# A change to a kernel

A Trainium2 kernel in raw Bass. Each change is traced through the code before it is run; then its result is given, and at the end why.

## The inputs

From the reference program:

~~~python
D_MODEL = 1024
BATCH = 1
SEQ = 1024
DEPTH = 1
DEC_BATCH = 1
DEC_SEQ = 512
PAST_LEN = 128
D_FF = 2816
N_HEADS_A = 8
N_KV_A = 2
HEAD_DIM_A = 64
GROUP_A = N_HEADS_A // N_KV_A
WINDOW = 128
BLOCK = 128
N_HEADS_B = 8
Q_LORA = 256
KV_LORA = 128
NOPE_B = 64
ROPE_B = 32
QK_DIM_B = NOPE_B + ROPE_B
V_DIM_B = 64
ROPE_THETA = 10000.0
EPS = 1e-6
A_Q = N_HEADS_A * HEAD_DIM_A
A_KV = N_KV_A * HEAD_DIM_A
IN_WIDTH = A_Q + 2 * A_KV + Q_LORA + KV_LORA + ROPE_B
MIX_WIDTH = N_HEADS_A * HEAD_DIM_A + N_HEADS_B * V_DIM_B
N_MOD = 9
kernel_name = "hymba_swa_mla_macaron_adaln_encoder"
_drawn_inputs = setup_inputs
def setup_inputs(seed: int = 0) -> dict:
    key = jax.random.key(seed)
    ks = jax.random.split(key, 32)
    f32 = jnp.float32
    def nrm(k, shape, std):
        return jax.random.normal(k, shape, f32) * std
    def gain(k, dim):
        return 1.0 + 0.02 * jax.random.normal(k, (DEPTH, dim), f32)
    L = DEPTH
    return {
        "x_prompt": nrm(ks[0], (BATCH, SEQ, D_MODEL), 1.0),
        "x_sample": nrm(ks[1], (DEC_BATCH, DEC_SEQ, D_MODEL), 1.0),
        "c_prompt": nrm(ks[2], (BATCH, D_MODEL), 1.0),
        "c_sample": nrm(ks[3], (DEC_BATCH, D_MODEL), 1.0),
        "ada_w": nrm(ks[4], (L, D_MODEL, N_MOD * D_MODEL), D_MODEL ** -0.5),
        "ada_b": nrm(ks[5], (L, N_MOD * D_MODEL), 0.02),
        "ffn1_norm": gain(ks[6], D_MODEL),
        "ffn1_wg": nrm(ks[7], (L, D_MODEL, D_FF), D_MODEL ** -0.5),
        "ffn1_wu": nrm(ks[8], (L, D_MODEL, D_FF), D_MODEL ** -0.5),
        "ffn1_wd": nrm(ks[9], (L, D_FF, D_MODEL), D_FF ** -0.5),
        "mix_norm": gain(ks[10], D_MODEL),
        "w_in": nrm(ks[11], (L, D_MODEL, IN_WIDTH), D_MODEL ** -0.5),
        "swa_q_norm": gain(ks[12], HEAD_DIM_A),
        "swa_k_norm": gain(ks[13], HEAD_DIM_A),
        "swa_sink": nrm(ks[14], (L, N_HEADS_A), 0.5),
        "mla_q_lora_norm": gain(ks[15], Q_LORA),
        "mla_w_uq": nrm(ks[16], (L, Q_LORA, N_HEADS_B * QK_DIM_B), Q_LORA ** -0.5),
        "mla_kv_lora_norm": gain(ks[17], KV_LORA),
        "mla_w_ukv": nrm(ks[18], (L, KV_LORA, N_HEADS_B * (NOPE_B + V_DIM_B)), KV_LORA ** -0.5),
        "mla_q_norm": gain(ks[19], QK_DIM_B),
        "mla_k_norm": gain(ks[20], QK_DIM_B),
        "w_out": nrm(ks[21], (L, MIX_WIDTH, D_MODEL), MIX_WIDTH ** -0.5),
        "ffn2_norm": gain(ks[22], D_MODEL),
        "ffn2_wg": nrm(ks[23], (L, D_MODEL, D_FF), D_MODEL ** -0.5),
        "ffn2_wu": nrm(ks[24], (L, D_MODEL, D_FF), D_MODEL ** -0.5),
        "ffn2_wd": nrm(ks[25], (L, D_FF, D_MODEL), D_FF ** -0.5),
        "final_norm": gain(ks[26], D_MODEL),
    }
def setup_inputs(seed=0):
    import zlib
    import numpy as np
    out = dict(_drawn_inputs(seed))
    spreads = {}
    factors = {'ffn1_norm': 6.682,
     'mix_norm': 8.0,
     'swa_q_norm': 8.0,
     'swa_k_norm': 8.0,
     'swa_sink': 8.0,
     'mla_q_lora_norm': 8.0,
     'mla_kv_lora_norm': 8.0,
     'mla_q_norm': 8.0,
     'mla_k_norm': 8.0,
     'ffn2_norm': 7.522,
     'final_norm': 2.823}
    for name, (base, spread) in spreads.items():
        noise = np.random.default_rng([zlib.crc32(name.encode()), seed]).standard_normal(out[name].shape)
        drawn = base * np.exp(spread * noise) if base else spread * noise
        out[name] = __import__('jax').numpy.asarray(drawn.astype(out[name].dtype))
    for name, factor in factors.items():
        out[name] = (out[name] * factor).astype(out[name].dtype)
    return out
~~~

## The kernel

This version passes the check below. Parts that the changes do not touch are left out, as marked.

~~~python
from contextlib import ExitStack
import concourse.bass as bass
import numpy as np
from concourse import mybir
F32 = mybir.dt.float32
F32R = mybir.dt.float32r
BF16 = mybir.dt.bfloat16
ALU = mybir.AluOpType
ACT = mybir.ActivationFunctionType
AX_X = mybir.AxisListType.X
P = 128
D = 1024
KD = D // P
S_PROMPT, S_SAMPLE = 1024, 512
TOK = S_PROMPT + S_SAMPLE
CH = 512
NCH = TOK // CH
NT = TOK // P
TPC = CH // P
F = 2816
FT = F // P
N_MOD = 9
NJ = N_MOD * KD
# ... lines 24 to 26 left out
QKB = NOPE + ROPE
QL, KVL = 256, 128
W_IN = HA * DA + 2 * KVA * DA + QL + KVL + ROPE
SH1, SC1, G1, SH2, SC2, G2, SH3, SC3, G3 = range(N_MOD)
# ... lines 31 to 33 left out
ROW_QN = ROW_KVL + 1
ROW_KN = ROW_QN + 1
ROW_C = ROW_KN + 1
NROW = ROW_C + 2 * KD
QR, PR, MR = 4, 3, 5
AR = 3
# ... lines 40 to 46 stand in the diff
            return ctx.enter_context(nc.semaphore(name))
        def sb(scope, name, shape, dt=F32):
            return scope.enter_context(nc.sbuf_tensor(name, shape, dt))
        PS = ctx.enter_context(nc.psum_tensor("PS", [P, 8, 512], F32))
        ident = sb(ctx, "ident", [P, P])
        ones = sb(ctx, "ones", [P, P])
        eps_col = sb(ctx, "eps_col", [P, 3])
        par = sb(ctx, "par", [P, NROW])
        mod = sb(ctx, "mod", [P, NJ, NCH])
        by_block = mod[:, :, :].rearrange("p (b r k) c -> p b r k c", b=3, r=3)
        hscale, hgate = by_block[:, :, 1, :, :], by_block[:, :, 2, :, :]
        silu_c = sb(ctx, "silu_c", [P, KD, 2])
        XT = sb(ctx, "XT", [P, KD, TOK])
        def placed(offset, items):
            with ExitStack() as e:
                if offset:
                    e.enter_context(nc.sbuf_tensor(f"pad_{items[0][0]}", [P, offset // 4], F32))
                return [e.enter_context(nc.sbuf_tensor(name, shape, dt)) for name, shape, dt in items]
        HW = 2 * KD * TOK * 4
        s0 = ExitStack()
        ada_w_sb = sb(s0, "ada_w_sb", [P, 2, KD, NCH, CH])
        s0.close()
        sH = ExitStack()
        H_hi = sb(sH, "H_hi", [P, KD, TOK], F32R)
        H_lo = sb(sH, "H_lo", [P, KD, TOK], F32R)
        s1 = ExitStack()
        XR = 4
        x_in = sb(s1, "x_in", [P, XR, D])
        s1.close()
        sW = ExitStack()
        W_hi = sb(sW, "W_hi", [P, 3, KD * P], F32R)
        W_lo = sb(sW, "W_lo", [P, 3, KD * P], F32R)
# ... lines 79 to 91 stand in the diff
        hid_g = sb(s3t, "hid_g", [P, 2, TOK])
        s3t.close()
        hid_lo = sb(s3, "hid_lo", [P, 2, TOK], F32R)
        s3.close()
        sW.close()
        sA = ExitStack()
        q_ring = sb(sA, "q_ring", [P, QR, 2, CH], F32R)
# ... lines 99 to 101 left out
        probs = sb(sA, "probs", [P, PR, CH])
        acc = sb(sA, "acc", [P, 2, CH])
        o_sb = sb(sA, "o_sb", [P, 2 * CH])
# ... lines 105 to 111 left out
        sA.close()
        sH.close()
        sS = ExitStack()
# ... lines 115 to 119 left out
        sS.close()
        uq_hi, uq_lo, ukv_hi, ukv_lo, win_hi, win_lo = placed(0, [
            ("uq_hi", [P, 2, HB * QKB], F32R), ("uq_lo", [P, 2, HB * QKB], F32R),
            ("ukv_hi", [P, HB * (NOPE + VB)], F32R), ("ukv_lo", [P, HB * (NOPE + VB)], F32R),
            ("win_hi", [P, KD, W_IN], F32R), ("win_lo", [P, KD, W_IN], F32R)])
        uq_in, = placed(6144, [("uq_in", [P, 2, HB * QKB], F32)])
        ukv_in, = placed(16384, [("ukv_in", [P, HB * (NOPE + VB)], F32)])
# ... lines 127 to 132 stand in the diff
        hn, qT_st, ht_hi, kT_st = placed(HW, [
            ("hn", [P, KD, P], F32), ("qT_st", [QKB, 2, HB, P], F32R), ("ht_hi", [P, KD, P], F32R),
            ("kT_st", [QKB, 2, HB, P], F32R)])
        rstd_m, gw_a, gw_b, rope_in, ropeb_in, tab_a, tab_bk, tab_bq, cT_hi, cT_lo = placed(HW + 24576, [
# ... lines 137 to 140 left out
        z_sb, z_sq, sw_hl, qb_sb, kb_sb, vb_sb, ht_lo = placed(HW + 37888, [
# ... lines 142 to 145 left out
        x_sqm, = placed(HW + 37888, [("x_sqm", [P, 2, 2, TOK], F32)])
# ... lines 147 to 178 left out
        ada_used, ada_kept, ada_turned = sem("ada_used"), sem("ada_kept"), sem("ada_turned")
# ... lines 180 to 184 left out
        mod_ready = sem("mod_ready")
        sq_ready = sem("sq_ready")
        sq_used = sem("sq_used")
        sq_paired = sem("sq_paired")
# ... lines 189 to 194 stand in the diff
        w_hi_ready = sem("w_hi_ready")
        w_ready = sem("w_ready")
        ffn_steps = sem("ffn_steps")
        silu_done = sem("silu_done")
        prod_done = sem("prod_done")
        hid_hi_done = sem("hid_hi_done")
# ... lines 201 to 261 left out
        block = ctx.enter_context(nc.Block())
        RS, WS, DS = 2, 3, 2
        NPAIR = FT // 2
# ... lines 265 to 271 stand in the diff
        def gu_step(f, it, n, c):
            return it * STEPS + (f * NPAIR * STEPS + STEPS + gu_order(f, it).index((n, c)) + 1)
        def down_step(f, it, i):
            return it * STEPS + (f * NPAIR * STEPS + STEPS + 4 * NCH + i + 1)
        def pair_start(f, it):
            return it * STEPS + (f * NPAIR * STEPS + STEPS)
# ... lines 278 to 289 left out
        def last_round(it):
            return isinstance(it, int) and it == NPAIR - 1
# ... lines 292 to 299 left out
        def ffn_loads(sp, f):
# ... lines 301 to 303 left out
            def body(it, ada):
                for n in range(UNITS):
# ... lines 306 to 313 left out
                    if n == 1 and f == 0 and isinstance(it, int) and it == 0:
# ... lines 315 to 319 left out
        def ffn_split_hi(act, f, it, n):
            act.wait_ge(raw_landed[n % RS], (it * (UNITS // RS) + (f * PER_FFN + n - n % RS) // RS + 1) * 16)
            act.wait_ge(ffn_steps, pair_start(f, it - 1) + 4 * NCH if n == 0 else
                        pair_start(f, it) if n < 3 else gu_step(f, it, n - 3, NCH - 1))
            act.activation(W_hi[:, n % WS, :], raw[:, n % RS, :], ACT.Copy).then_inc(w_hi_ready, 1)
        def ada_sum(dve, it, r):
            a = r % 2
            dve.wait_ge(ada_red, ada_unit(it, r) + 1)
            for k in range(KD):
# ... lines 329 to 334 left out
                for s in range(2):
                    acc_, w, c = ada_acc[:, a, s, :], ada_r[:, i % AR, k % 2, :], silu_c[:, k, s:s + 1]
                    if k == 0:
                        mm = dve.tensor_scalar(acc_, w, c, None, ALU.mult)
                    else:
                        mm = dve.scalar_tensor_tensor(out=acc_, in0=w, scalar=c, in1=acc_, op0=ALU.mult, op1=ALU.add)
                mm.then_inc(ada_chain, 1)
        def ffn_split_lo(pool, f):
# ... lines 343 to 348 stand in the diff
            ffn_rounds(pool, f, body)
        def three_pass(pe, out, w_hi, w_lo, m_hi, m_lo, first, last):
            pe.matmul(out, w_hi, m_hi, start=first, stop=False)
            pe.matmul(out, w_hi, m_lo, start=False, stop=False)
            return pe.matmul(out, w_lo, m_hi, start=False, stop=last)
        def ada_reduce(pe, it, r):
# ... lines 355 to 357 left out
            for s in range(2):
                mm = pe.matmul(PS[:, 6, 2 * r + s:2 * r + s + 1], ada_acc[:, r % 2, s, :], ones[:, 0:1],
                               start=True, stop=True)
            mm.then_inc(ada_red, 1)
        def ffn_pe(pe, f):
            def body(it, ada):
                for n, c in gu_order(f, it):
                    t, role = n // 2, n % 2
                    pe.wait_ge(w_ready, it * UNITS + (f * PER_FFN + n + 1 + RS))
# ... lines 367 to 378 stand in the diff
                        sums_pe(pe, 2, NCH - 1, 1)
                for t in range(2):
                    pe.wait_ge(w_ready, it * UNITS + (f * PER_FFN + 5 + t + RS))
                if ada:
                    pe.wait_ge(ada_mod_kept, it)
                for c in range(NCH):
                    pe.wait_ge(hid_ready, it * 6 + (f * FT * NCH + NCH + c + 1 + 3))
                    for m in range(KD):
                        i = c * KD + m
                        pe.wait_ge(acc_done, it * (NCH * KD) + (f * NPAIR * NCH * KD + i + 1))
                        for t in range(2):
                            w = slice(m * P, (m + 1) * P)
                            col = slice(c * CH, (c + 1) * CH)
                            mm = three_pass(pe, PS[:, 6 + i % DS, :], W_hi[:, 1 + t, w], W_lo[:, 1 + t, w],
                                            hid_hi[:, t, col], hid_lo[:, t, col], t == 0, t == 1)
                        mm.then_inc(ffn_steps, 1)
                        if f == 1 and last_round(it) and c > 0 and m % 2 == 1:
                            y_turn(pe, (c - 1) * TPC + m // 2)
                    if f == 0 and last_round(it) and c > 0:
                        sums_pe(pe, 1, c - 1)
                if f == 0 and last_round(it):
                    sums_pe(pe, 1, NCH - 1)
                if f == 1 and last_round(it):
# ... lines 402 to 424 stand in the diff
                if f == 0 and last_round(it):
                    for c in range(NCH):
                        mix_weight_hi(act, ((0, 1, 2, 3), (4, 5, 6), (7, 8, 9))[c])
# ... lines 428 to 432 left out
        def ada_mods(dve, it):
            dve.wait_ge(ada_red, it * ADA_PER + 2)
            out = PS[:, 6, 0:2 * ADA_PER].rearrange("p (j s) -> p j s", s=2)
            for c in range(NCH):
                mm = dve.tensor_tensor(mod[:, bass.ds(it * ADA_PER + (ADA_FIRST - ADA_PER), ADA_PER), c],
                                       out[:, :, int(c * CH >= S_PROMPT)],
                                       par[:, bass.ds(it * ADA_PER + (ADA_FIRST - ADA_PER), ADA_PER)], ALU.add)
            mm.then_inc(ada_mod_kept, 1)
        def ffn_dve(dve, f):
            g = 2 * f
            def body(it, ada):
                for t in range(2):
                    for r in range(3 * t, 3 * t + 3) if ada else ():
                        ada_sum(dve, it, r)
                    for c in range(NCH):
                        i = t * NCH + c
                        dve.wait_ge(silu_done, it * 6 + (f * FT * NCH + i + 1 + 3))
                        dve.wait_ge(ffn_steps, gu_step(f, it, 2 * t + 1, c))
                        col = slice(c * CH, (c + 1) * CH)
                        dve.tensor_tensor(PS[:, 3 + c, :], hid_g[:, t, col], PS[:, 3 + c, :], ALU.mult).then_inc(prod_done, 1)
                        dve.wait_ge(hid_hi_done, it * 6 + (f * FT * NCH + i + 1))
                        dve.tensor_tensor(hid_lo[:, t, col], PS[:, 3 + c, :], hid_hi[:, t, col].bitcast(F32),
# ... lines 455 to 460 stand in the diff
                    c, m = i // KD, i % KD
                    dve.wait_ge(ffn_steps, down_step(f, it, i))
                    xt = XT[:, m, c * CH:(c + 1) * CH]
                    dve.scalar_tensor_tensor(out=xt, in0=PS[:, 6 + i % DS, :], scalar=hgate[:, g, m, c:c + 1], in1=xt,
                                             op0=ALU.mult, op1=ALU.add).then_inc(acc_done, 1)
                    if f == 1 and last_round(it) and c > 0 and m % 2 == 0 and i > KD:
                        y_scale(dve, (c - 1) * TPC + m // 2 - 1 if m > 0 else (c - 1) * TPC - 1)
                    if f == 0 and last_round(it):
                        if i == KD + 5:
                            pair_up(dve, 1, 0)
                        if i == 2 * KD + 3:
                            root_dve(dve, 1, 0)
                        if i == 2 * KD + 5:
                            pair_up(dve, 1, 1)
# ... lines 475 to 477 left out
                if f == 0 and last_round(it):
                    root_dve(dve, 1, 1)
                    pair_up(dve, 1, 2)
                    root_dve(dve, 1, 2)
            ffn_rounds(dve, f, body)
        def later_mods(dve):
            dve.wait_ge(ada_mod_kept, ADA_ITS)
            for b in (1, 2):
                for c in range(NCH):
                    sc, g = (SC1, SC2, SC3)[b] * KD, (G1, G2, G3)[b] * KD
                    dve.scalar_tensor_tensor(out=hscale[:, b, :, c], in0=mod[:, sc:sc + KD, c], scalar=1.0,
                                             in1=par[:, ROW_G + b * KD:ROW_G + (b + 1) * KD],
                                             op0=ALU.add, op1=ALU.mult)
                    mm = dve.tensor_scalar(hgate[:, b, :, c], mod[:, g:g + KD, c], (0.5, 1.0, 0.5)[b], None, ALU.mult)
            mm.then_inc(gate_ready, 1)
            dve.wait_ge(gate_ready, 2)
        NPP = KD // 2
        def sq_slot(i, j):
            if i // NCH == 1:
                return x_sqm[:, j % 4 // 2, j % 2, 0:CH]
            return x_sq[:, j % 4, :]
        def rstd_of(i):
            c = i % NCH
            return rstd_m[:, c * CH:(c + 1) * CH] if i // NCH == 1 else rstd[:, c, :]
        def sums_act(act, b, c, span=(0, KD)):
            i, col = b * NCH + c, slice(c * CH, (c + 1) * CH)
            if b == 1:
                act.wait_ge(acc_done, DS + (NPAIR - 1) * NCH * KD + (c + 1) * KD)
            for j in range(*span):
# ... lines 507 to 511 left out
                act.wait_ge(sq_used, i * NPP + j // 2 + 1)
                act.activation(sq_slot(i, j), XT[:, k, col], ACT.Square).then_inc(sq_ready, 1)
        def pair_up(eng, b, c, half=None):
            i = b * NCH + c
# ... lines 516 to 521 stand in the diff
            act.activation(rstd_of(i), PS[:, (6, 5, 6)[b], :], ACT.Sqrt, bias=eps_col[:, 0:1],
                           scale=1.0 / D).then_inc(root_ready, 1)
        def sums_pe(pe, b, c, half=None):
            i = b * NCH + c
            pe.wait_ge(root_ready, i + 1)
            for p in range(NPP) if half is None else range(2 * half, 2 * half + 2):
                pe.wait_ge(sq_paired, i * NPP + p + 1)
                pe.matmul(PS[:, (6, 5, 6)[b], :], ones[:, :], sq_slot(i, 2 * p), start=(p == 0),
                          stop=(p == NPP - 1)).then_inc(sq_used, 1)
        def root_dve(dve, b, c):
            i = b * NCH + c
# ... lines 533 to 542 stand in the diff
                dve.wait_ge(rstd_ready, 2 * f * NCH + c + 1)
# ... lines 544 to 556 stand in the diff
        ada_src = io["ada_w"][0].rearrange("(k p) n -> p k n", p=P)
        def ada_home(b):
            return (b % 2, b // 2) if b < 4 else (b - 4, 2)
        def ada_block_load(sp, b):
            half, c = ada_home(b)
            sp.dma_start(ada_w_sb[:, half, :, c, :], ada_src[:, :, b * CH:(b + 1) * CH]).then_inc(ada_landed[b], 16)
        def start_loads(sp):
            sp.wait_ge(consts_set, 1)
            for src, r0, nr, w in row_plan:
                sp.dma_start(rows[r0:r0 + nr, 0:w], src).then_inc(rows_landed, 16)
# ... lines 567 to 586 left out
        def ada_block(pe, b):
# ... lines 588 to 591 left out
            if b >= 2:
                pe.wait_ge(ada_kept, b - 1)
# ... lines 594 to 596 left out
            mm.then_inc(ada_used, 1)
        def ada_turn(pe, b):
            pe.wait_ge(ada_kept, b + 1)
            if b >= 4:
                pe.wait_ge(root_ready, NCH + 1)
            for j in range(CH // P):
                o = (b * (CH // P) + j) * 2
                mm = pe.transpose(PS[:, 5 if b < 4 else 6, o:o + 2], ada_row[:, b % 2, j * P:(j + 1) * P], ident[0:2, 0:2])
            mm.then_inc(ada_turned, 1)
        def start_pe(pe):
            pe.sem_inc(x_turned, 2)
            pe.sem_inc(sq_used, 2)
            pe.sem_inc(ffn_steps, STEPS)
            pe.sem_inc(ada_red, 2)
            pe.wait_ge(rows_landed, 16 * len(row_plan))
            pe.wait_ge(consts_landed, 16)
# ... lines 613 to 631 stand in the diff
                act.wait_ge(x_turned, t + 3)
                act.activation(XT[:, 4:8, t * P:(t + 1) * P],
                               PS[:, 2 * (t % 2) + 1, :].rearrange("p (k m) -> p k m", k=4), ACT.Copy) \
                   .then_inc(x_kept_s, 1)
        def ada_keep(act, b):
            act.wait_ge(ada_used, b + 1)
            if b >= 2:
                act.wait_ge(ada_turned, b - 1)
            act.activation(ada_row[:, b % 2, :], PS[0:2, ada_bank(b), :], ACT.Copy).then_inc(ada_kept, 1)
        def start_act(act):
            act.sem_inc(x_kept_s, 2)
            act.sem_inc(silu_done, 3)
            act.sem_inc(root_ready, 1)
            act.wait_ge(par_psum, 1)
            act.activation(silu_c[:, :, :].rearrange("p k s -> p s k"),
                           PS[:, 4, ROW_C:ROW_C + 2 * KD].rearrange("p (s k) -> p s k", s=2), ACT.Silu) \
# ... lines 648 to 655 left out
            ada_keep(act, 0)
            sums_act(act, 0, 2)
            ada_keep(act, 1)
# ... lines 659 to 677 stand in the diff
                dve.tensor_copy(XT[:, 0:4, t * P:(t + 1) * P],
                                PS[:, 2 * (t % 2), :].rearrange("p (k m) -> p k m", k=4)).then_inc(x_kept_v, 1)
        def start_dve(dve):
            dve.sem_inc(x_kept_v, 2)
            dve.sem_inc(ada_chain, 2 * AR)
            dve.sem_inc(prod_done, 3)
            dve.sem_inc(h_ready, KD)
            dve.sem_inc(hid_ready, 3)
            dve.sem_inc(acc_done, 2)
            dve.memset(ones[:, :], 1.0)
            for i, n in enumerate((1, DA, QKB)):
                dve.memset(eps_col[:, i:i + 1], EPS * n)
            dve.memset(rows[:, :], 1.0).then_inc(consts_set, 1)
# ... lines 691 to 701 left out
            for c in range(NCH):
                mm = dve.tensor_tensor(mod[:, 0:2 * KD, c], out[:, 0:2 * KD, int(c * CH >= S_PROMPT)], par[:, 0:2 * KD], ALU.add)
            mm.then_inc(mod_copied, 1)
            dve.wait_ge(mod_copied, 1)
            for c in range(NCH):
                mm = dve.scalar_tensor_tensor(out=hscale[:, 0, :, c], in0=mod[:, SC1 * KD:(SC1 + 1) * KD, c], scalar=1.0,
# ... lines 708 to 717 stand in the diff
                mm = dve.tensor_tensor(mod[:, 2 * KD:3 * KD, c], out[:, 2 * KD:3 * KD, int(c * CH >= S_PROMPT)],
                                       par[:, 2 * KD:3 * KD], ALU.add)
            mm.then_inc(mod_copied, 1)
            dve.wait_ge(mod_copied, 2)
            mm = dve.tensor_scalar(hgate[:, 0, :, :], mod[:, G1 * KD:(G1 + 1) * KD, :], 0.5, None, ALU.mult)
            mm.then_inc(gate_ready, 1)
            dve.wait_ge(gate_ready, 1)
        def mix_weight_loads(sp):
            sp.wait_ge(ffn_steps, gu_step(0, NPAIR - 1, 3, NCH - 1))
            for i, (src, raw_, _, _) in enumerate(mix_pieces):
                sp.dma_start(raw_, src).then_inc(mw_landed[i], 16)
        def mix_weight_hi(act, pieces):
            for i in pieces:
                act.wait_ge(mw_landed[i], 16)
                act.activation(mix_pieces[i][2], mix_pieces[i][1], ACT.Copy).then_inc(mw_hi_ready, 1)
        def mix_weight_lo(pool):
            for i, (_, raw_, hi, lo) in enumerate(mix_pieces):
                pool.wait_ge(mw_hi_ready, i + 1)
                pool.tensor_tensor(lo, raw_, hi.bitcast(F32), ALU.subtract).then_inc(mw_ready, 1)
# ... lines 737 to 788 left out
        def act_h(act, u):
            act.wait_ge(gN.sem, gN.at(u, "x"))
            for k in range(KD):
                i = act.activation(hn[:, k, :], hn[:, k, :], ACT.Identity, bias=mod[:, SH2 * KD + k, chunk_of(u)],
                                   scale=hscale[:, 1, k, chunk_of(u)])
            i.then_inc(*aN.tick("h"))
        def act_h_hi(act, u):
            act.wait_ge(aN.sem, aN.at(u, "h"))
            act.wait_ge(pZ.sem, pZ.at(u - 1, "z"))
            act.activation(ht_hi[:, :, :], hn[:, :, :], ACT.Copy).then_inc(*aN.tick("h_hi"))
        def act_z1(act, u):
# ... lines 800 to 804 left out
            for b, (n0, n1) in enumerate(Z_COLS):
                i = act.activation(z_sb[:, n0:n1], PS[:, b, 0:n1 - n0], ACT.Copy)
            i.then_inc(*aZ.tick("z_copied"))
        def act_z2(act, u):
# ... lines 809 to 817 left out
            act.activation(st[:, 10:11], st[:, 10:11], ACT.Sqrt, bias=eps_col[:, 0:1], scale=1.0 / QL)
            act.activation(st[:, 11:12], st[:, 11:12], ACT.Sqrt, bias=eps_col[:, 0:1], scale=1.0 / KVL) \
               .then_inc(*aZ.tick("c_root"))
            act.wait_ge(vZ.sem, vZ.at(u, "sums"))
            act.activation(st[:, 0:8], st[:, 0:8], ACT.Sqrt, bias=eps_col[:, 1:2])
            act.activation(st[:, 8:10], st[:, 8:10], ACT.Sqrt, bias=eps_col[:, 0:1], scale=1.0 / DA) \
               .then_inc(*aZ.tick("qk_root"))
        def act_l(act, u):
            act.wait_ge(pL.sem, pL.at(u, "latent_T"))
            act.wait_ge(pM.sem, pM.at(u - 1, "kv"))
            for j in range(3):
                r = (ROW_QL, ROW_QL + 1, ROW_KVL)[j]
                i = act.activation(cT_hi[:, j, :], PS[:, 3, j * P:(j + 1) * P], ACT.Copy, scale=par[:, r:r + 1])
            i.then_inc(*aL.tick("cT_hi"))
        def act_m(act, u):
# ... lines 833 to 836 left out
            act.activation(q2, PS[:, 6:8, 0:384], ACT.Copy)
# ... lines 838 to 841 left out
            act.activation(vb_sb[:, :, 0:VB], kv[:, :, NOPE:NOPE + VB], ACT.Copy).then_inc(*aM.tick("v_copied"))
            act.wait_ge(vM.sem, vM.at(u, "q_sum"))
            act.activation(m_sq[:, :, 0:NOPE], kv[:, :, 0:NOPE], ACT.Square).then_inc(*aM.tick("k_square"))
            act.activation(st[:, 16:24], st[:, 16:24], ACT.Sqrt, bias=eps_col[:, 2:3]).then_inc(*aM.tick("q_root"))
            act.wait_ge(vM.sem, vM.at(u, "k_sum"))
            act.activation(st[:, 24:32], st[:, 24:32], ACT.Sqrt, bias=eps_col[:, 0:1], scale=1.0 / QKB) \
               .then_inc(*aM.tick("k_root"))
        def act_t(act, u):
            act.wait_ge(pT_.sem, pT_.at(u, "qT"))
            act.wait_ge(mq_written, (u - 1) * 32 + 64)
            act.activation(qT_st[:, 0, :, :].rearrange("p (b h) t -> p b (h t)", b=2), PS[0:QKB, 4:6, :], ACT.Copy,
                           scale=par[0:QKB, ROW_QN:ROW_QN + 1]).then_inc(*aT.tick("qT"))
            act.wait_ge(pT_.sem, pT_.at(u, "kT"))
            act.wait_ge(mk_written, (u - 1) * 32 + 64)
            act.activation(kT_st[:, 0, :, :].rearrange("p (b h) t -> p b (h t)", b=2), PS[0:QKB, 6:8, :], ACT.Copy,
                           scale=par[0:QKB, ROW_KN:ROW_KN + 1]).then_inc(*aT.tick("kT"))
        def act_s(act, u):
            act.wait_ge(pS.sem, pS.at(u, "swT"))
            act.wait_ge(sw_written, (u - 1) * 16 + 32)
            act.activation(sw_hl[:, 0, :], PS[:, 4:6, :].rearrange("p b c -> p (b c)")[:, 0:5 * P], ACT.Copy) \
               .then_inc(*aS.tick("swT"))
        def dve_z(dve, u):
# ... lines 864 to 866 left out
            dve.tensor_scalar(z_sb[:, 768:1024], z_sb[:, 768:1024], st[:, 10:11], None, ALU.mult)
            dve.tensor_scalar(z_sb[:, 1024:1152], z_sb[:, 1024:1152], st[:, 11:12], None, ALU.mult) \
               .then_inc(*vZ.tick("ckv"))
            dve.tensor_reduce(st[:, 0:10], z_sq[:, 0:640].rearrange("p (h d) -> p h d", d=DA), AX_X, ALU.add) \
# ... lines 871 to 878 left out
            dve.tensor_tensor(zqk, zqk, st[:, 0:10, None].to_broadcast([P, HA + KVA, DA]), ALU.mult) \
# ... lines 880 to 883 left out
            for z, n, s, h0 in ((zq, HA, 0, 0), (zk, KVA, 1, HA)):
                for a in range(2):
                    f = slice(a * hd, (a + 1) * hd)
                    g = slice((1 - a) * hd, (2 - a) * hd)
# ... lines 888 to 895 left out
            dve.tensor_tensor(z_sq[:, :], z_sb[:, 0:640], z_sq[:, :], ALU.add).then_inc(*vZ.tick("qk"))
        def dve_s(dve, u):
            dve.wait_ge(aS.sem, aS.at(u, "swT"))
            dve.tensor_tensor(sw_hl[:, 1, :], PS[:, 4:6, :].rearrange("p b c -> p (b c)")[:, 0:5 * P],
                              sw_hl[:, 0, :].bitcast(F32), ALU.subtract).then_inc(*vS.tick("sw_lo"))
# ... lines 901 to 907 left out
        def dve_m(dve, u):
            dve.wait_ge(aM.sem, aM.at(u, "q_copied"))
            dve.tensor_reduce(st[:, 16:24], m_sq[:, :, :], AX_X, ALU.add).then_inc(*vM.tick("q_sum"))
# ... lines 911 to 919 left out
            dve.tensor_tensor(qr, qr, tab_bq[:, 0:1, :].to_broadcast([P, HB, ROPE]), ALU.mult).then_inc(*vM.tick("rot1"))
            dve.wait_ge(vM.sem, vM.at(u, "rot1"))
            dve.tensor_tensor(qr, qr, m_t, ALU.add).then_inc(*vM.tick("q_rope"))
# ... lines 923 to 928 left out
            dve.tensor_reduce(st[:, 24:32], m_sq[:, :, 0:NOPE], AX_X, ALU.add).then_inc(*vM.tick("k_red"))
# ... lines 930 to 940 left out
            dve.tensor_tensor(kb_sb[:, :, NOPE:QKB], krr[:, bass.ds(u, 1), :].to_broadcast([P, HB, ROPE]),
                              rk.to_broadcast([P, HB, ROPE]), ALU.mult).then_inc(*vM.tick("k_rope"))
        def dve_t(dve, u):
            for i, (name, lo, st_, row, written) in enumerate((("qT", "q_lo", qT_st, ROW_QN, mq_written),
# ... lines 945 to 947 left out
                dve.scalar_tensor_tensor(out=st_[:, 1, :, :].rearrange("p (b h) t -> p b (h t)", b=2),
                                         in0=PS[0:QKB, 4 + 2 * i:6 + 2 * i, :], scalar=par[0:QKB, row:row + 1],
                                         in1=hi.bitcast(F32), op0=ALU.mult, op1=ALU.subtract).then_inc(*vT.tick(lo))
        def pool_x(pool, u):
            static = isinstance(u, int)
            pool.wait_ge(rstd_ready, NCH + u // TPC + 1 if static else 2 * NCH)
# ... lines 954 to 958 left out
        def pool_ones(pool, u):
            if isinstance(u, int) and u == 0:
                pool.wait_ge(sq_used, 2 * NCH * NPP + 2)
# ... lines 962 to 966 left out
        def pool_z(pool, u):
# ... lines 968 to 971 left out
            pool.tensor_tensor(tab_bk[:, :, :].rearrange("p v d -> p (v d)"), gw_b[:, 1, :, :].rearrange("p v d -> p (v d)"),
                               rope_in[:, 2 * DA:], ALU.mult).then_inc(*gZ.tick("tables"))
# ... lines 974 to 986 left out
        def pool_m(pool, u):
            pool.wait_ge(ropeb_landed, u * 16 + 16)
            pool.wait_ge(vM.sem, vM.at(u - 1, "rot1"))
            pool.tensor_tensor(tab_bq[:, :, :].rearrange("p v d -> p (v d)"), gw_b[:, 0, :, :].rearrange("p v d -> p (v d)"),
                               ropeb_in[:, :], ALU.mult).then_inc(*gM.tick("table"))
# ... lines 992 to 1212 left out
        def act_max_row(act, un):
            act.wait_ge(m_turned, un.u + 1)
            r, which = (DA, 1) if un.swa else (QKB, 0)
            act.activation(q_ring[r:r + 1, un.slot, which, :], PS[r:r + 1, 6, :], ACT.Copy, scale=-1.0).then_inc(m_row, 1)
# ... lines 1217 to 1231 left out
        def act_turn(act, un):
            if un.u in turn_no:
                act.wait_ge(o_turned, turn_no[un.u] + 1)
                dst, src = o_place(H_hi, un)
                act.activation(dst, src, ACT.Copy).then_inc(o_hi_done, 1)
        def act_acc(act, un):
# ... lines 1238 to 1240 left out
            act.activation(acc[0:VW, un.rd, :], PS[0:VW, 4, :], ACT.Copy).then_inc(acc_kept, 1)
# ... lines 1242 to 1277 left out
        def dve_scale(dve, un):
# ... lines 1279 to 1300 left out
            dve.tensor_tensor(o, v, by, ALU.mult).then_inc(o_scaled, 1)
        def dve_turn(dve, un):
            if un.u in turn_no:
# ... lines 1304 to 1306 left out
                dve.tensor_tensor(dst, src, hi.bitcast(F32), ALU.subtract).then_inc(o_lo_done, 1)
# ... lines 1308 to 1344 left out
        def attention_loads(sp):
# ... lines 1346 to 1357 left out
            def load_q(un):
# ... lines 1359 to 1367 left out
                else:
                    c = un.tile0 * P
                    sp.dma_start(q_ring[0:QKB, un.slot, :, :].bitcast(F32),
                                 scr_qb[:, :, un.head, c:c + CH].rearrange("i p c -> p i c")).then_inc(q_landed[un.slot], 16)
# ... lines 1372 to 1425 left out
        def wo_split_hi(act, i):
# ... lines 1427 to 1429 left out
            act.activation(W_hi[:, i % WS, :], raw[:, i % RS, :], ACT.Copy).then_inc(wo_hi, 1)
        def wo_split_lo(pool, i):
            pool.wait_ge(wo_hi, i + 1)
            pool.tensor_tensor(W_lo[:, i % WS, :], raw[:, i % RS, :], W_hi[:, i % WS, :].bitcast(F32), ALU.subtract) \
                .then_inc(wo_ready, 1)
        def wo_act(act):
            for i in range(NCH * KD):
                wo_split_hi(act, i)
                c, m = i // KD, i % KD
                if m == 0 and c >= 2:
                    for k in (6, 7):
                        apply_act(act, 1, c - 2, k)
# ... lines 1442 to 1447 left out
                if m >= 6 and c >= 1:
                    for k in range(3 * (m - 6), 3 * (m - 5)):
                        apply_act(act, 1, c - 1, k)
            for n, span in enumerate(((4, 6), (6, KD), ())):
                act.wait_ge(wo_done, NCH * KD - WS + n + 1)
                ffn_split_hi(act, 1, 0, n)
                if n == 0:
                    for k in (6, 7):
                        apply_act(act, 1, NCH - 2, k)
# ... lines 1457 to 1459 left out
            for k in range(KD):
                apply_act(act, 1, NCH - 1, k)
        def wo_pool(pool):
            for i in range(NCH * KD):
                wo_split_lo(pool, i)
                if i % KD == 6:
                    pair_up(pool, 2, i // KD, 0)
                if i % KD == 2 and i > KD:
                    pair_up(pool, 2, i // KD - 1, 1)
        def wo_pe(pe):
            pe.wait_ge(o_lo_done, len(turns_out))
            pe.wait_ge(exps_done, len(steps))
            for i in range(NCH * KD):
# ... lines 1473 to 1476 left out
                for k in range(KD):
                    w, col = slice(k * P, (k + 1) * P), slice(c * CH, (c + 1) * CH)
                    mm = three_pass(pe, PS[:, i % WOB, :], W_hi[:, i % WS, w], W_lo[:, i % WS, w],
                                    H_hi[:, k, col], H_lo[:, k, col], k == 0, k == KD - 1)
                mm.then_inc(wo_done, 1)
                if m == 6:
                    sums_pe(pe, 2, c, 0)
                if c > 0 and m == 2:
                    sums_pe(pe, 2, c - 1, 1)
        def wo_dve(dve):
            for i in range(NCH * KD):
                c, m = i // KD, i % KD
                if c > 0 and m == 4:
                    root_dve(dve, 2, c - 1)
                    apply_dve(dve, 1, c - 1, (0, 3))
                if c > 0 and m == 5:
                    apply_dve(dve, 1, c - 1, (3, 6))
                if c > 0 and m == 6:
                    apply_dve(dve, 1, c - 1, (6, KD + 1))
                dve.wait_ge(wo_done, i + 1)
                xt = XT[:, m, c * CH:(c + 1) * CH]
                dve.scalar_tensor_tensor(out=xt, in0=PS[:, i % WOB, :], scalar=hgate[:, 1, m, c:c + 1], in1=xt,
                                         op0=ALU.mult, op1=ALU.add).then_inc(wo_added, 1)
            pair_up(dve, 2, NCH - 1, 1)
            root_dve(dve, 2, NCH - 1)
            apply_dve(dve, 1, NCH - 1, (0, KD + 1))
        def y_bank(t):
            return 2 * (t % 3)
        def y_turn(pe, t):
# ... lines 1506 to 1508 left out
            for k in range(KD):
                mm = pe.transpose(PS[:, y_bank(t) + k // 4, (k % 4) * P:(k % 4 + 1) * P], XT[:, k, t * P:(t + 1) * P],
# ... lines 1511 to 1514 left out
        def last_act(act):
            for t in range(NT):
# ... lines 1517 to 1521 left out
                act.activation(y_st[:, t, 1:2], y_st[:, t, 0:1], ACT.Sqrt, bias=eps_col[:, 0:1], scale=1.0 / D) \
                   .then_inc(y_root, 1)
        def y_scale(dve, t):
# ... lines 1525 to 1531 left out
            dve.scalar_tensor_tensor(out=y_sb[:, t % YR, :], in0=y_psum(t), scalar=y_st[:, t, 1:2], in1=fgain[:, :],
                                     op0=ALU.mult, op1=ALU.mult).then_inc(y_scaled, 1)
        def last_dma(sp):
            sp.wait_ge(ffn_steps, gu_step(1, NPAIR - 1, 3, NCH - 1))
# ... lines 1536 to 1584 left out
            wo_dve(dve)
            ffn_dve(dve, 1)
        @block.gpsimd
        def _(pool):
# ... lines 1589 to 1595 stand in the diff
            attention_pool(pool)
            wo_pool(pool)
            ffn_split_lo(pool, 1)
INPUTS = ["x_prompt", "x_sample", "c_prompt", "c_sample", "ada_w", "ada_b", "ffn1_norm", "ffn1_wg", "ffn1_wu",
# ... lines 1600 to 1633 left out
~~~

## The check

Each version is built for the chip and then run in the instruction-level simulator with its race detector on. The run must end, and the outputs must be finite and agree with the reference within bounds. A version can fail by a data race, a semaphore race, a deadlock, NaN or inf, wrong values, a read of memory that it has not written, or a refusal by the build. The simulator fills memory that was never written with NaN and refuses most reads of bytes that still belong to an earlier tile. The race detector takes semaphore waits and drains, with what follows from them, as order. Queue order serves between TensorE's matmuls and transposes, except in the row-tile case below; on another engine it does not order a compute instruction's write after an earlier compute instruction's read, whatever the distance. It also counts as data races, when nothing orders them, two engines on one PSUM bank and 32-partition quadrant, reads included; two matmuls from different row tiles of one tiling mode into one bank and quadrant; and two Pool instructions in which different Q7 cores both read or both write the same 16 partitions, the cores being counted from each operand's start partition. A wait on an engine's compute instruction covers its earlier compute instructions. Most reads of SBUF or PSUM bytes last written under another tensor's name are refused, padding included.

## Change 1, to the kernel above

~~~diff
--- before.py
+++ after.py
@@ -40,7 +40,7 @@
 ADA_FIRST = 3 * KD
 ADA_ITS = 8
 ADA_PER = (NJ - ADA_FIRST) // ADA_ITS
-ADA_AT = (1, 2, 3, 7, 8, 9)
+ADA_AT = (1, 3, 4, 7, 8, 9)
 def build(nc, io):
     with ExitStack() as ctx:
         def sem(name):
@@ -79,13 +79,6 @@
         raw = sb(sW, "raw", [P, 2, KD * P])
         ada_r = sb(sW, "ada_r", [P, AR, 2, P])
         ada_acc = sb(sW, "ada_acc", [P, 2, 2, P])
-        s2 = ExitStack()
-        rows = sb(s2, "rows", [P, P])
-        ada_row = sb(s2, "ada_row", [2, 2, CH])
-        x_sq = sb(s2, "x_sq", [P, 4, CH])
-        rstd = sb(s2, "rstd", [P, NCH, CH])
-        xn = sb(s2, "xn", [P, 2, CH])
-        s2.close()
         s3 = ExitStack()
         hid_hi = sb(s3, "hid_hi", [P, 2, TOK], F32R)
         s3t = ExitStack()
@@ -127,6 +120,11 @@
         win_in, st, krs, krr, kr_t, kr_r = placed(58368, [
             ("win_in", [P, KD, W_IN], F32), ("st", [P, 32], F32), ("krs", [P, 16], F32), ("krr", [P, NT, ROPE], F32),
             ("kr_t", [P, ROPE], F32), ("kr_r", [P, ROPE], F32)])
+        ada_row, = placed(HW + 32768, [("ada_row", [2, 2, CH], F32)])
+        rstd, xr = placed(HW + 39936, [("rstd", [P, NCH, CH], F32), ("xr", [P, 2, CH], F32)])
+        x_sq, = placed(HW + 50176, [("x_sq", [P, 4, CH], F32)])
+        xn2, = placed(HW + 32768, [("xn2", [P, 2, CH], F32)])
+        xn, rows = placed(HW + 56320, [("xn", [P, 2, CH], F32), ("rows", [P, P], F32)])
         YR = 4
         y_sb, y_sq, fgain = placed(0, [("y_sb", [P, YR, D], F32), ("y_sq", [P, 2, D], F32), ("fgain", [P, D], F32)])
         y_st, = placed(HW + 24576, [("y_st", [P, NT, 2], F32)])
@@ -189,6 +187,7 @@
         root_ready = sem("root_ready")
         rstd_ready = sem("rstd_ready")
         xn_ready = sem("xn_ready")
+        xr_ready, xr_done, sq_second = sem("xr_ready"), sem("xr_done"), sem("sq_second")
         hi_ready = sem("hi_ready")
         h_ready = sem("h_ready")
         raw_landed = [sem(f"raw_landed{i}") for i in range(2)]
@@ -265,7 +264,11 @@
         UNITS = 6
         PER_FFN = NPAIR * UNITS
         STEPS = NCH * 4 + NCH * KD
+        def first_round(f, it):
+            return f == 0 and isinstance(it, int) and it == 0
         def gu_order(f, it):
+            if first_round(f, it):
+                return [(n, c) for c in range(NCH) for n in range(2)] + [(n, c) for n in (2, 3) for c in range(NCH)]
             if f == 1 and isinstance(it, int) and it == 0:
                 return [(0, 0), (0, 1), (1, 0), (1, 1), (0, 2), (1, 2)] + [(n, c) for n in (2, 3) for c in range(NCH)]
             return [(n, c) for n in range(4) for c in range(NCH)]
@@ -343,6 +346,8 @@
             base = f * PER_FFN
             def body(it, ada):
                 for n in range(UNITS):
+                    if first_round(f, it) and 0 < n < NCH:
+                        apply_pool_first(pool, n)
                     pool.wait_ge(w_hi_ready, it * UNITS + (base + n + 1))
                     pool.tensor_tensor(W_lo[:, n % WS, :], raw[:, n % RS, :], W_hi[:, n % WS, :].bitcast(F32),
                                        ALU.subtract).then_inc(w_ready, 1)
@@ -367,12 +372,17 @@
                     if n == 0:
                         pe.wait_ge(h_ready, (f * NCH + c + 2) * KD)
                     pe.wait_ge((silu_done, hid_ready)[role], it * 6 + (f * FT * NCH + t * NCH + c + 1))
+                    if first_round(f, it) and (n, c) == (1, 1):
+                        pe.wait_ge(ada_kept, 6)
                     for k in range(KD):
                         col = slice(c * CH, (c + 1) * CH)
                         w = slice(k * P, (k + 1) * P)
                         mm = three_pass(pe, PS[:, 3 * role + c, :], W_hi[:, n % WS, w], W_lo[:, n % WS, w],
                                         H_hi[:, k, col], H_lo[:, k, col], k == 0, k == KD - 1)
                     mm.then_inc(ffn_steps, 1)
+                    if first_round(f, it) and (n, c) == (1, NCH - 1):
+                        ada_turn(pe, 4)
+                        ada_turn(pe, 5)
                     if ada and n * NCH + c in ADA_AT:
                         ada_reduce(pe, it, ADA_AT.index(n * NCH + c))
                     if f == 1 and isinstance(it, int) and it == 0 and (n, c) == (0, 0):
@@ -402,23 +412,32 @@
                     for j in range(TPC):
                         y_turn(pe, (NCH - 1) * TPC + j)
             ffn_rounds(pe, f, body)
+        def hid_silu(act, f, it, t, c):
+            act.wait_ge(ffn_steps, gu_step(f, it, 2 * t, c))
+            act.activation(hid_g[:, t, c * CH:(c + 1) * CH], PS[:, c, :], ACT.Silu).then_inc(silu_done, 1)
+        def hid_high(act, f, it, t, c):
+            i = t * NCH + c
+            act.wait_ge(prod_done, it * 6 + (f * FT * NCH + i + 1 + 3))
+            if i == 0:
+                act.wait_ge(ffn_steps, pair_start(f, it))
+            act.activation(hid_hi[:, t, c * CH:(c + 1) * CH], PS[:, 3 + c, :], ACT.Copy).then_inc(hid_hi_done, 1)
         def ffn_act(act, f):
             def body(it, ada):
                 for n in range(4):
-                    if n == 3 or not isinstance(it, int) or it > 0:
+                    if n == 3 and not first_round(f, it) or not isinstance(it, int) or it > 0:
                         ffn_split_hi(act, f, it, n)
                 for t in range(2):
                     for c in range(NCH + 1):
                         if c < NCH:
-                            act.wait_ge(ffn_steps, gu_step(f, it, 2 * t, c))
-                            act.activation(hid_g[:, t, c * CH:(c + 1) * CH], PS[:, c, :], ACT.Silu).then_inc(silu_done, 1)
-                        if c > 0:
-                            i = t * NCH + c - 1
-                            act.wait_ge(prod_done, it * 6 + (f * FT * NCH + i + 1 + 3))
-                            if i == 0:
-                                act.wait_ge(ffn_steps, pair_start(f, it))
-                            act.activation(hid_hi[:, t, (c - 1) * CH:c * CH], PS[:, 3 + c - 1, :],
-                                           ACT.Copy).then_inc(hid_hi_done, 1)
+                            hid_silu(act, f, it, t, c)
+                        if first_round(f, it) and t == 0 and c == 2:
+                            ffn_split_hi(act, 0, 0, 3)
+                        if first_round(f, it) and t == 0 and c == 0:
+                            hid_high(act, f, it, 0, 0)
+                            apply_act_first(act, 2)
+                            ffn_split_hi(act, 0, 0, 2)
+                        elif c > 0 and not (first_round(f, it) and t == 0 and c == 1):
+                            hid_high(act, f, it, t, c - 1)
                     if t == 0:
                         ffn_split_hi(act, f, it, 4)
                         ffn_split_hi(act, f, it, 5)
@@ -455,6 +474,11 @@
                                           ALU.subtract).then_inc(hid_ready, 1)
                         if ada and i == NCH:
                             ada_mods(dve, it)
+                        if first_round(f, it) and i == 0:
+                            dve.wait_ge(ada_used, 6)
+                            apply_dve_first(dve, 2)
+                        if first_round(f, it) and i == NCH - 1:
+                            first_gates(dve)
                 if f == 0 and last_round(it):
                     later_mods(dve)
                 for i in range(NCH * KD):
@@ -516,6 +540,20 @@
             for p in range(NPP) if half is None else range(2 * half, 2 * half + 2):
                 eng.wait_ge(sq_ready, i * KD + 2 * p + 2)
                 eng.tensor_tensor(sq_slot(i, 2 * p), sq_slot(i, 2 * p), sq_slot(i, 2 * p + 1), ALU.add).then_inc(sq_paired, 1)
+        def fold_up(pool, c):
+            for h in range(2):
+                for p in range(2 * h, 2 * h + 2):
+                    pool.wait_ge(sq_ready, c * KD + 2 * p + 2)
+                    pool.tensor_tensor(sq_slot(c, 2 * p), sq_slot(c, 2 * p), sq_slot(c, 2 * p + 1), ALU.add) \
+                        .then_inc((sq_paired, sq_second)[p % 2], 1)
+                pool.wait_ge(sq_paired, c * NPP + 2 * h + 1)
+                pool.wait_ge(sq_second, 2 * c + h + 1)
+                pool.tensor_tensor(sq_slot(c, 4 * h), sq_slot(c, 4 * h), sq_slot(c, 4 * h + 2), ALU.add).then_inc(sq_paired, 1)
+        def sums_first(pe, c):
+            pe.wait_ge(root_ready, c + 1)
+            for h in range(2):
+                pe.wait_ge(sq_paired, c * NPP + 2 * h + 2)
+                pe.matmul(PS[:, 6, :], ones[:, :], sq_slot(c, 4 * h), start=(h == 0), stop=(h == 1)).then_inc(sq_used, 2)
         def root_act(act, b, c):
             i = b * NCH + c
             act.wait_ge(sq_used, i * NPP + (NPP + 2))
@@ -533,10 +571,49 @@
             dve.wait_ge(root_ready, i + 2)
             dve.reciprocal(rstd_of(i), rstd_of(i)).then_inc(rstd_ready, 1)
         def apply_act(act, f, c, k):
-            i, col = f * NCH + c, slice(c * CH, (c + 1) * CH)
-            act.wait_ge(xn_ready, i * KD + (k + 1))
-            act.activation(H_hi[:, k, col], xn[:, k % 2, :], ACT.Identity,
+            i, col = c, slice(c * CH, (c + 1) * CH)
+            act.wait_ge(xn_ready, NCH * KD // 2 + i * KD + (k + 1))
+            act.activation(H_hi[:, k, col], xn2[:, k % 2, :], ACT.Identity,
                            bias=mod[:, (SH1, SH3)[f] * KD + k, c:c + 1]).then_inc(hi_ready, 1)
+        def apply_pool_first(pool, c):
+            for k in range(1, KD, 2):
+                if c == 0 and k == 1:
+                    pool.wait_ge(rstd_ready, NCH)
+                if k >= 5 or c > 0:
+                    pool.wait_ge(h_ready, (c + 1) * KD + k - 3)
+                pool.tensor_tensor(xr[:, k // 2 % 2, :], XT[:, k, c * CH:(c + 1) * CH], rstd[:, c, :], ALU.mult) \
+                    .then_inc(xr_ready, 1)
+        def apply_act_first(act, c):
+            col = slice(c * CH, (c + 1) * CH)
+            for k in range(KD):
+                shift, scale = mod[:, SH1 * KD + k, c:c + 1], hscale[:, 0, k, c:c + 1]
+                n = c * (KD // 2) + k // 2 + 1
+                if k % 2 == 0:
+                    act.wait_ge(xn_ready, n)
+                    act.activation(H_hi[:, k, col], xn[:, k // 2 % 2, :], ACT.Identity, bias=shift).then_inc(hi_ready, 1)
+                else:
+                    act.wait_ge(xr_ready, n)
+                    act.activation(H_hi[:, k, col], xr[:, k // 2 % 2, :], ACT.Identity, bias=shift, scale=scale)
+                    act.activation(xr[:, k // 2 % 2, :], xr[:, k // 2 % 2, :], ACT.Identity, bias=shift, scale=scale) \
+                       .then_inc(xr_done, 1)
+        def apply_dve_first(dve, c):
+            col = slice(c * CH, (c + 1) * CH)
+            dve.wait_ge(rstd_ready, c + 1)
+            for k in range(0, KD + 2, 2):
+                if k < KD:
+                    dve.wait_ge(h_ready, (c + 1) * KD + max(k - 3, 0))
+                    dve.scalar_tensor_tensor(out=xn[:, k // 2 % 2, :], in0=XT[:, k, col],
+                                             scalar=hscale[:, 0, k, c:c + 1], in1=rstd[:, c, :],
+                                             op0=ALU.mult, op1=ALU.mult).then_inc(xn_ready, 1)
+                if k > 0:
+                    j, n = k - 2, c * (KD // 2) + k // 2
+                    dve.wait_ge(hi_ready, n)
+                    dve.scalar_tensor_tensor(out=H_lo[:, j, col], in0=xn[:, j // 2 % 2, :],
+                                             scalar=mod[:, SH1 * KD + j, c:c + 1], in1=H_hi[:, j, col].bitcast(F32),
+                                             op0=ALU.add, op1=ALU.subtract).then_inc(h_ready, 1)
+                    dve.wait_ge(xr_done, n)
+                    dve.tensor_tensor(H_lo[:, j + 1, col], xr[:, j // 2 % 2, :], H_hi[:, j + 1, col].bitcast(F32),
+                                      ALU.subtract).then_inc(h_ready, 1)
         def apply_dve(dve, f, c, span=(0, KD + 1)):
             i, col = f * NCH + c, slice(c * CH, (c + 1) * CH)
             if span[0] == 0:
@@ -544,13 +621,13 @@
             for k in range(*span):
                 if k < KD:
                     dve.wait_ge(h_ready, (i + 1) * KD + max(k - 1, 0))
-                    dve.scalar_tensor_tensor(out=xn[:, k % 2, :], in0=XT[:, k, col],
+                    dve.scalar_tensor_tensor(out=xn2[:, k % 2, :], in0=XT[:, k, col],
                                              scalar=hscale[:, 2 * f, k, c:c + 1], in1=rstd[:, c, :],
                                              op0=ALU.mult, op1=ALU.mult).then_inc(xn_ready, 1)
                 if k > 0:
                     j = k - 1
-                    dve.wait_ge(hi_ready, i * KD + (j + 1))
-                    dve.scalar_tensor_tensor(out=H_lo[:, j, col], in0=xn[:, j % 2, :],
+                    dve.wait_ge(hi_ready, NCH * KD // 2 + c * KD + (j + 1))
+                    dve.scalar_tensor_tensor(out=H_lo[:, j, col], in0=xn2[:, j % 2, :],
                                              scalar=mod[:, (SH1, SH3)[f] * KD + j, c:c + 1],
                                              in1=H_hi[:, j, col].bitcast(F32),
                                              op0=ALU.add, op1=ALU.subtract).then_inc(h_ready, 1)
@@ -613,19 +690,19 @@
             pe.transpose(PS[:, 4, 0:NROW], rows[0:NROW, :], ident[0:NROW, 0:NROW]).then_inc(par_psum, 1)
             x_turn(pe, 0)
             x_turn(pe, 1)
-            sums_pe(pe, 0, 0)
+            sums_first(pe, 0)
             x_turn(pe, 2)
             pe.wait_ge(silu_ready, 1)
             ada_block(pe, 0)
-            sums_pe(pe, 0, 1)
+            sums_first(pe, 1)
             ada_block(pe, 1)
             ada_turn(pe, 0)
-            sums_pe(pe, 0, 2)
+            sums_first(pe, 2)
             for b in range(2, 6):
                 ada_block(pe, b)
-                if b != 4:
+                if b < 4:
                     ada_turn(pe, b - 1)
-                if b % 2 == 1:
+                if b == 3:
                     ada_turn(pe, b)
         def x_keep(act, c):
             for t in range(c * TPC, (c + 1) * TPC):
@@ -659,19 +736,14 @@
             root_act(act, 0, 2)
             ada_keep(act, 2)
             ada_keep(act, 3)
-            act.wait_ge(mod_ready, 1)
-            for k in range(KD):
-                apply_act(act, 0, 0, k)
             act.wait_ge(x_turned, NT + 2)
             ffn_split_hi(act, 0, 0, 0)
             ffn_split_hi(act, 0, 0, 1)
+            act.wait_ge(mod_ready, 1)
+            apply_act_first(act, 0)
             ada_keep(act, 4)
-            for k in range(KD):
-                apply_act(act, 0, 1, k)
+            apply_act_first(act, 1)
             ada_keep(act, 5)
-            for k in range(KD):
-                apply_act(act, 0, 2, k)
-            ffn_split_hi(act, 0, 0, 2)
         def x_keep_dve(dve, c):
             for t in range(c * TPC, (c + 1) * TPC):
                 dve.wait_ge(x_turned, t + 3)
@@ -708,10 +780,9 @@
                                               in1=par[:, ROW_G:ROW_G + KD], op0=ALU.add, op1=ALU.mult)
             mm.then_inc(mod_ready, 1)
             dve.wait_ge(mod_ready, 1)
-            apply_dve(dve, 0, 0)
-            apply_dve(dve, 0, 1)
-            dve.wait_ge(ada_used, 6)
-            apply_dve(dve, 0, 2)
+            apply_dve_first(dve, 0)
+            apply_dve_first(dve, 1)
+        def first_gates(dve):
             dve.wait_ge(ada_turned, 6)
             out = PS[:, 6, 0:2 * ADA_FIRST].rearrange("p (j s) -> p j s", s=2)
             for c in range(NCH):
@@ -1589,7 +1660,8 @@
             start_counts(pool, "pool")
             pool.sem_inc(w_ready, RS)
             for c in range(NCH):
-                pair_up(pool, 0, c)
+                fold_up(pool, c)
+            apply_pool_first(pool, 0)
             ffn_split_lo(pool, 0)
             mix_weight_lo(pool)
             mix_pool(pool)
~~~

### Trace

1. Hunks, in order.
   - `ADA_AT` moves two reduce positions.
   - The `s2` scope goes. `ada_row`, `rstd`, `xr`, `x_sq`, `xn2`, `xn` and `rows` get explicit offsets.
   - New semaphores `xr_ready`, `xr_done`, `sq_second`.
   - `first_round` and a new `gu_order` for the first round of f = 0.
   - `ffn_split_lo` calls `apply_pool_first` for chunks 1 and 2.
   - `ffn_pe` gains an `ada_kept` wait and takes turns 4 and 5 (bank 6).
   - `ffn_act` is split into `hid_silu` and `hid_high`, with chunk 2 applied inside the round.
   - `ffn_dve` takes chunk 2 and `first_gates`.
   - `fold_up` and `sums_first` replace `pair_up` and `sums_pe` for block 0.
   - `apply_act` and `apply_dve` use `xn2` and new counts. The `apply_*_first` trio is new.
   - The start sequences of PE, ACT, DVE and Pool are reordered.

2. Layout. HW = 2·8·1536·4 = 98304. Relative to HW: `W_hi` 0, `W_lo` 12288, `raw` 24576, `ada_r` 32768 to 35840, `ada_acc` to 37888, `hid_hi` 37888 to 50176, `hid_g` and `hid_lo` 50176 to 62464. New names: `ada_row` 32768 to 36864, `rstd` 39936 to 46080, `xr` 46080 to 50176, `x_sq` 50176 to 58368, `xn2` 32768 to 36864, `xn` 56320 to 60416, `rows` to 60928. The old `s2` also ended at 60928, so space does not grow.

3. Does the first round overwrite live buffers? `hid_hi[:, 0, 0:CH]` is 37888 to 39936, just below `rstd`. `hid_g` for t = 0 is 50176 to 56320, below `xn`. ACT writes both while chunk 2 is pending, and `xr`, `rstd` and `xn` are untouched by them. `x_sq` slots under `hid_g` were read by PE before the first gate step, and `act.wait_ge(ffn_steps, ...)` covers those earlier PE instructions. `hid_hi[:, 0, CH:2*CH]` lands on `rstd[0]`, which serves only chunk 0. That closes.

4. `fold_up` counts. For chunk c, p = 0 takes `sq_paired` to 4c+1 and p = 1 takes `sq_second` to 2c+1. The fold waits for both and gives 4c+2; the second half ends at 4c+4. `sums_first` waits 4c+2 and 4c+4 and adds 2 to `sq_used` each time, so chunk 0 ends at 2+4 = 6, which is `i * NPP + (NPP + 2)`. ACT at j = 4 needs 3 and has 4 after half 0. The read after write between Pool instructions is waited for. No deadlock here.

5. `apply_dve_first`, chunk 0. `h_ready` starts at 8. k = 0 and k = 2 wait 8 and write `xn` slots 0 and 1. Then j = 0 waits `hi_ready` 1 and `xr_done` 1, and `h_ready` reaches 10. k = 4 waits 9, so the DVE's own read of slot 0 has completed, and `hi_ready` 1 covers ACT's read. k = 6 waits 11, which j = 2 supplies. Chunk 1 starts at 16. `hi_ready` counts 4 per chunk, 12 in all, matching `NCH * KD // 2` in `apply_dve`. These counts close.

6. `apply_pool_first`, chunk 0. k = 1 and 3 fill `xr` slots 0 and 1. k = 5 waits `h_ready` 8+2 = 10, after the DVE's subtract that reads slot 0. That subtract waited for `xr_done`, so ACT is finished too. In chunk 1, k = 1 waits 16−2 = 14; the last user of slot 0 in chunk 0 was k = 5, whose `h_ready` count is 14. Pool against the others closes.

7. `apply_act_first`, odd k. The lines are
   `act.wait_ge(xr_ready, n)`
   `act.activation(H_hi[:, k, col], xr[:, k // 2 % 2, :], ...)`
   `act.activation(xr[:, k // 2 % 2, :], xr[:, k // 2 % 2, :], ...).then_inc(xr_done, 1)`.
   For c = 0, k = 1: the first activation reads `xr` slot 0 (HW+46080 to 48128, all 128 partitions). The next overwrites exactly those bytes. What orders the write after the first one's read? The first has no `then_inc`, and no wait or drain stands between the two. Both are on ACT, whose queue the Trainium skill's TensorE page calls strict FIFO. Yet the check grants queue order only between TensorE instructions and says that on another engine it does not order a write after an earlier read, whatever the distance. The `xr_ready` wait precedes both, so it orders neither against the other. This pair is unordered.

8. Could the second activation's own read save it? In-place use inside one instruction is not the issue; the conflicting read belongs to the previous instruction. The rest of the code guards this case. `apply_dve_first` waits `h_ready` before rewriting an `xn` slot that only DVE and ACT read. `hid_lo`, which lies on `hid_g`, is written by DVE only after `hid_hi_done`, which follows `prod_done` of the DVE's own read. No such chain exists at `xr`. The pair recurs for k = 1, 3, 5, 7 in all three chunks.

9. Remaining places. `ada_row` now lies on `ada_r`. Turns 4 and 5 read it after step (1,2). ACT's split of unit 4 waits only for that step, so whether the first `ada_r` load of round 1 is ordered after turn 5 depends on the left-out lines of `ffn_loads`. That stays open. `ada_acc` is written by DVE after `first_gates` has waited `ada_turned` 6, so it closes.

10. `ADA_AT` with r = 0, 1, 2 after steps 1, 3, 4: sum 2 needs only reduce 0, already issued at step 1. No cycle. In f = 1, `xn2` shares bytes only with the f = 0 `ada_r` and `ada_acc` and with attention buffers, and DVE first writes it after `wo_done`. It closes.

11. Does anything fail before step 7? Start-up reaches `apply_act_first(act, 0)` after `mod_ready`, and the printed lines show no stuck wait before it. Values are right if ACT runs in order, so wrong numbers are not the forecast. The certain fault is the unordered read and rewrite of `xr` by two adjacent ACT instructions, present on every schedule. The `ada_row` question is only possible, and later. The forecast is a data race on `xr`.

Verdict before the run: it fails with a data race (chance of passing: 5 in 100).

### Result

The version passed the check.

## Why change 1 passed

A near version deadlocked:

~~~text
DeadlockException: Deadlock detected!
simulate(): machine quiescent with 14 timeline(s) still parked — deadlock:
  Core 0: DVE waits for ACT, ACT waits for PE, PE waits for DVE.
  The program has branches, so an instruction said to be still to come may never run.
  Core 0: DVE is stuck at I-11607 (EventSemaphore, just before kernel.py:468): silu_done (Sem147) is 3 and must be >= 4. ACT I-9293 (Activation, kernel.py:416) would add 1, but comes 2 instructions after I-9291, where ACT is stuck; 41 more instructions would add to it.
  Core 0: ACT
~~~

From that version to this one (the hunks that bear on the fault; 4 others are left out):

~~~diff
--- before.py
+++ after.py
@@ -424,5 +425,5 @@
             def body(it, ada):
                 for n in range(4):
-                    if n == 3 or not isinstance(it, int) or it > 0:
+                    if n == 3 and not first_round(f, it) or not isinstance(it, int) or it > 0:
                         ffn_split_hi(act, f, it, n)
                 for t in range(2):
@@ -430,4 +431,6 @@
                         if c < NCH:
                             hid_silu(act, f, it, t, c)
+                        if first_round(f, it) and t == 0 and c == 2:
+                            ffn_split_hi(act, 0, 0, 3)
                         if first_round(f, it) and t == 0 and c == 0:
                             hid_high(act, f, it, 0, 0)
~~~

The weakest place is the first round's split of unit 3 on ACT. `ffn_split_hi` for n = 3 waits for `gu_step(f, it, n - 3, NCH - 1)`, the step of (0, 2), fifth in the new order. PE runs (0, 2) only after `h_ready` reaches (2 + 2)·8 = 32, so chunk 2 must be applied first. DVE applies it after i = 0, which needs `silu_done` at 4, and that comes from `hid_silu` for c = 0 on ACT.

The near version kept `if n == 3 or ...`, putting the split ahead of that silu. Its message shows the cycle DVE, ACT, PE, with `silu_done` at 3 and 4 needed.

This version skips the early split with `n == 3 and not first_round(f, it)` and issues it at `t == 0 and c == 2`, after `hid_silu` for c = 2 has waited for the same (0, 2) step. Its `ffn_steps` wait is then already met. The rule comes from the code and the message: ACT waits block everything behind them.

Change 1 also moves the later applies to `xn2`. `xn` slot 0 lies at HW + 56320, exactly `x_sq` slot 3, which block 2 uses too. That hazard likely explains the move; no run shows it.

The trace in hindsight. Step 7 decided the forecast wrongly. It took the two activations on `xr[:, k // 2 % 2, :]` as a certain race under the check's sentence on a write after an earlier read. The simulator passed that pair. The sentence as printed does seem to cover it; likely the in-place second activation, reading the same bytes, is treated differently, but nothing printed shows why. Step 8 set the in-place read aside as not the issue, and step 11 repeated the race as certain on every schedule; the pass bears out neither. For the chip the Trainium skill calls ScalarE's queue strict FIFO, and the pass settles nothing there.

Step 11 looked for stuck waits only up to `apply_act_first(act, 0)`. No step walked `if n == 3 and not first_round(f, it)` or the moved split, though `gu_order`, the `h_ready` wait and the DVE wait on `silu_done` are printed and yield the cycle that had to be avoided.

Step 3 credits PE with reading the `x_sq` slots under `hid_g`. `sq_slot(c, 4 * h)` is always slot 0; Pool reads slots 1 to 3, ordered through `sq_paired`. Step 10 says that `xn2` shares bytes only with `ada_r`, `ada_acc` and attention buffers; `ada_row` is placed at the same HW + 32768 and covers the same 4096 bytes.

To carry over. When a change moves part of a producer's work into a consumer's round, walk each engine's first round in issue order and check that no wait precedes an increment on which the awaited step depends.
